# A change to a kernel

A Trainium2 kernel in Tile. Each change is traced through the code before it is run; then its result is given, and at the end why.

## The inputs

From the reference program:

~~~python
D_MODEL = 1024
BATCH = 1
SEQ = 512
DEPTH = 2
N_MIXERS = 2
BLOCK_Q = 128
EPS = 1e-6
FOX_HEADS = 16
FOX_HEAD_DIM = D_MODEL // FOX_HEADS
FOX_IN = 3 * D_MODEL + FOX_HEADS
FORGET_BIAS_INIT = 3.0
MLA_HEADS = 16
MLA_Q_RANK = 384
MLA_KV_RANK = 256
MLA_NOPE_DIM = 64
MLA_ROPE_DIM = 32
MLA_V_DIM = 64
MLA_QK_DIM = MLA_NOPE_DIM + MLA_ROPE_DIM
MLA_IN = MLA_Q_RANK + MLA_KV_RANK + MLA_ROPE_DIM
ROPE_THETA = 10000.0
N_GROUPS = 4
EXPERTS_PER_GROUP = 4
N_EXPERTS = N_GROUPS * EXPERTS_PER_GROUP
TOP_K_IN_GROUP = 2
D_EXPERT = 256
N_FOX_LAYERS = (DEPTH + 1) // 2
N_MLA_LAYERS = DEPTH // 2
kernel_name = "fox_mla_hier_moe_adaln_trunk"
~~~

The reference program's inputs, by name, type and shape:

~~~text
x: float32 [1, 512, 1024]
c: float32 [1, 1024]
positions: int32 [1, 512]
w_ada: float32 [2, 1024, 6144]
b_ada: float32 [2, 6144]
mix_norm: float32 [2, 1024]
ffn_norm: float32 [2, 1024]
fox_w_in: float32 [1, 1024, 3088]
fox_b_f: float32 [1, 16]
fox_q_norm: float32 [1, 64]
fox_k_norm: float32 [1, 64]
fox_w_out: float32 [1, 1024, 1024]
mla_w_in: float32 [1, 1024, 672]
mla_q_lat_norm: float32 [1, 384]
mla_kv_lat_norm: float32 [1, 256]
mla_w_uq: float32 [1, 384, 1536]
mla_w_ukv: float32 [1, 256, 2048]
mla_q_norm: float32 [1, 96]
mla_k_norm: float32 [1, 96]
mla_w_out: float32 [1, 1024, 1024]
moe_w_grp: float32 [2, 1024, 4]
moe_b_grp: float32 [2, 4]
moe_w_rt: float32 [2, 1024, 16]
moe_b_rt: float32 [2, 16]
moe_w_gate: float32 [2, 16, 1024, 256]
moe_w_up: float32 [2, 16, 1024, 256]
moe_w_down: float32 [2, 16, 256, 1024]
~~~

## The kernel

This version passes the check below. Parts that the changes do not touch are left out, as marked.

~~~python
import math
from contextlib import ExitStack
import numpy as np
import concourse.bass as bass
import concourse.tile as tile
from concourse import mybir
F32 = mybir.dt.float32
F32R = mybir.dt.float32r
BF16 = mybir.dt.bfloat16
I32 = mybir.dt.int32
AF = mybir.ActivationFunctionType
OP = mybir.AluOpType
# ... lines 13 to 15 left out
P = 128
D = 1024
S = 512
NT = S // P
KC = D // P
# ... lines 21 to 24 left out
N_EXP = 16
D_EXP = 256
CAP = 100
N_OVF = 10
FOX_LAG = 2
MLA_LAG = 4
QR, KVR, RD = 384, 256, 32
QKD = 96
THETA = 10000.0
XE, PLACE = 3, 4
MRAW2, MRAW3 = (2, 1), 2
NRAW, NSP = 8, 4
W0, W1, WE = ("fadg", "fadg"), ("ddgg", "ddgg"), "dddg"
GB = 16
NFIRST = 2
HPOOL = (1, 3)
# ... lines 41 to 46 stand in the diff
    def __init__(self, ctx, tc, io):
        self.ctx, self.tc, self.nc, self.io = ctx, tc, tc.nc, io
    def setup(self):
        ctx, tc, nc = self.ctx, self.tc, self.nc
        pool = lambda name, bufs=1, **k: ctx.enter_context(tc.tile_pool(name=name, bufs=bufs, **k))
        self.const = pool("const")
        self.small = pool("small", 2)
        self.wraw = pool("wraw", NRAW)
        self.wsp = pool("wsp", NSP)
        self.psum = pool("psum", 1, space=PSUM)
        self.dram = pool("dram", 1, space=DRAM)
        c = self.const
        jp = self.wraw.tile([P, P], I32, name="jp", tag="wraw")
        nc.gpsimd.iota(jp, pattern=[[1, P]], base=0, channel_multiplier=-1)
        self.ident = c.tile([P, P], F32, name="ident")
        nc.vector.tensor_scalar(self.ident, jp, 0.0, None, op0=OP.is_equal)
# ... lines 63 to 71 left out
        nc.vector.tensor_scalar(self.ranks[1], self.ranks[3], -2.0, 1.0, op0=OP.mult, op1=OP.add)
        nc.vector.memset(self.ranks[2], -1.0)
        self.prow = c.tile([P, 1], F32, name="prow")
        nc.gpsimd.iota(self.prow, pattern=[[0, 1]], base=0, channel_multiplier=1,
                       allow_small_or_imprecise_dtypes=True)
        self.first32 = c.tile([P, 1], F32, name="first32")
        nc.vector.tensor_reduce(self.first32, self.ident[:, 0:P:32], axis=AX.X, op=OP.add)
        self.eps = c.tile([P, 1], F32, name="eps")
        nc.vector.memset(self.eps, EPS)
    def ps(self, tag, shape=(P, 512)):
        bufs = {"mm": 2, "s": 2, "pt": 2, "pv": 1, "ad": 1}[tag]
        return self.psum.tile([P, 512], F32, name="ps_" + tag, tag=tag, bufs=bufs)
    def mm3(self, out, lhs, rhs, start, stop):
        mm = self.nc.tensor.matmul
        (lh, ll), (rh, rl) = lhs, rhs
        mm(out, lh, rh, start=start, stop=False)
        mm(out, lh, rl, start=False, stop=False)
        mm(out, ll, rh, start=False, stop=stop)
    def split(self, shape, src, name, eng=None, pool=None):
        hi, lo = (pool.tile(shape, F32R, name=name + a) if pool else
                  self.wsp.tile(shape, F32R, name=name + a, tag="w" + a) for a in "hl")
        self.nc.scalar.copy(hi, src)
        (eng or self.nc.vector).tensor_sub(lo, src, hi.bitcast(F32))
        return hi, lo
    def rsqrt(self, ssq, n, inv_n, name, add=None):
        nc, sm = self.nc, self.small
        y = sm.tile([P, n], F32, name="rsy" + name)
        nc.scalar.activation(y, ssq, AF.Ln, bias=self.eps if add is None else add, scale=inv_n)
        nc.scalar.activation(y, y, AF.Exp, scale=-0.5)
        v = sm.tile([P, n], F32, name="rsv" + name)
        nc.vector.tensor_scalar(v, ssq, inv_n, EPS if add is None else add, op0=OP.mult, op1=OP.add)
# ... lines 103 to 105 left out
        nc.vector.scalar_tensor_tensor(y, t, 1.5, y, op0=OP.add, op1=OP.mult)
# ... lines 107 to 111 left out
    def cond(self):
# ... lines 113 to 115 left out
        cs = c.tile([P, KC], F32, name="csil")
        nc.scalar.activation(cs, cc, AF.Silu)
        self.crep = c.tile([P, KC, 32], F32, name="crep")
        nc.vector.tensor_copy(self.crep, cs.unsqueeze(2).to_broadcast([P, KC, 32]))
    def ada_load(self, i, pair, k):
        out = []
        for u in range(2):
            w = self.wraw.tile([P, D], F32, name="wraw", tag="wraw")
            self.nc.sync.dma_start(w, _ap(self.io["w_ada"], i * D * 6 * D + k * P * 6 * D + (2 * pair + u) * D,
                                          [[6 * D, P], [1, D]]))
            out.append(w)
        return out
    def advance(self, work):
        while work:
            if next(work[0], self) is not self:
                return
            work.pop(0)
    def ada(self, i, pair, rows):
        nc, sm = self.nc, self.small
        bias, norm = (self.wraw.tile([P, 512], F32, name=f"ab{u}", tag="wraw") for u in range(2))
        nc.sync.dma_start(bias, _ap(self.io["b_ada"], i * 6 * D + pair * 2 * D, [[512, 4], [0, 32], [1, 512]]))
        if pair != 1:
            g0 = 64 if pair == 0 else 0
            src = self.io["mix_norm" if pair == 0 else "ffn_norm"]
            nc.sync.dma_start(norm[g0:g0 + 64], _ap(src, i * D, [[512, 2], [0, 32], [1, 512]]))
        p = self.ps("ad")
        nxt = self.ada_load(i, pair, 0)
        for k in range(KC):
            ws, nxt = nxt, self.ada_load(i, pair, k + 1) if k + 1 < KC else None
            for g in range(4):
                nc.tensor.matmul(p[32 * g:32 * g + 32, :], self.crep[:, k, :],
                                 ws[g // 2][:, (g % 2) * 512:(g % 2) * 512 + 512],
# ... lines 148 to 152 left out
        if pair != 1:
            r = out[g0:g0 + 64]
            nc.vector.scalar_tensor_tensor(r, r, 1.0, norm[g0:g0 + 64], op0=OP.add, op1=OP.mult)
        rows[i, pair] = self.dram.tile([4, 512], F32, name=f"arows{i}{pair}")
        nc.sync.dma_start(rows[i, pair], out[0:P:32, :])
    def ada_first(self, pool):
        nc = self.nc
        bias, norm = (pool.tile([P, 2, 256], F32, name=f"ab{u}") for u in range(2))
        for half in range(2):
            part = lambda name, u: _ap(self.io[name], u * D + half * 512, [[256, 2], [0, 32], [1, 256]])
# ... lines 163 to 166 left out
            for k in range(KC):
                w = self.wraw.tile([P, 2, 512], F32, name="wraw", tag="wraw")
                nc.sync.dma_start(w, _ap(self.io["w_ada"], k * P * 6 * D + half * 512, [[6 * D, P], [D, 2], [1, 512]]))
# ... lines 170 to 175 left out
            rows = pool.tile([P, 256], F32, name=f"arows{half}")
            nc.vector.tensor_add(rows, p, bias[:, half, :])
            r = rows[64:]
            nc.vector.scalar_tensor_tensor(r, r, 1.0, norm[64:, half, :], op0=OP.add, op1=OP.mult)
            t = self.ps("pt").rearrange("p (c r) -> p c r", c=4)[:, 0:2, :]
            for c in range(2):
                nc.tensor.transpose(t[:, c, :], rows[:, c * P:(c + 1) * P], self.ident)
# ... lines 183 to 185 left out
    def bcast(self, pool, rows, u, name):
        t = pool.tile([P, D], F32, name=name)
        self.nc.sync.dma_start(t[0:1, :], _ap(rows, u * D, [[0, 1], [1, D]]))
        self.nc.gpsimd.partition_broadcast(t, t[0:1, :])
        return t
    def rms(self, xt, junk, table=False):
# ... lines 192 to 211 left out
    def first_rows(self, pool, x, hT, begin):
# ... lines 213 to 215 left out
        for t in range(NT):
            xt = x[t]
# ... lines 218 to 223 left out
        for half in range(2):
# ... lines 225 to 234 left out
            begun = next(begin)
# ... lines 236 to 240 left out
            pair = tuple(pool.tile([P, 13, P], F32R, name=f"pt{x}{b}") for x in "hl")
# ... lines 242 to 261 left out
    def prob_T(self, pr, i, PT):
# ... lines 263 to 266 left out
        sl = (slice(None), slice(i, 4 * i + 1, 3), slice(None))
# ... lines 268 to 330 left out
    def fox_begin(self, hT, pool):
        nc = self.nc
        mm = nc.tensor.matmul
        ps = [self.ps("mm" if t < 2 else "s") for t in range(NT)]
        f = self.ps("ad")
        ws, wfs = {}, None
        def rows(t, ks):
# ... lines 338 to 360 left out
    def fox_weights(self, pr, units=range(4)):
        W = 3 * D + H
        out = []
        for u in units:
            raw = self.wraw.tile([P, 2, 3, P], F32, name="wraw", tag="wraw")
# ... lines 366 to 373 left out
        p = self.ps("mm")
# ... lines 375 to 377 left out
    def fox_norm(self, p, t, qn, V2, pool):
# ... lines 379 to 383 left out
        nc.vector.tensor_reduce(ssq, sq, axis=AX.X, op=OP.add)
# ... lines 385 to 388 left out
        nc.scalar.copy(V2[:, t, :, 0:HD], pv)
        nc.vector.tensor_sub(V2[:, t, :, HD:], pv, V2[:, t, :, 0:HD].bitcast(F32))
    def fox_stack(self, qn, g2, pool, slots):
        nc = self.nc
        QS, KH = (slots.tile([P, 2, 512], F32R, name=n, tag=n, bufs=2) for n in ("QS", "KH"))
        KL = pool.tile([P, 512], F32R, name="KL", tag="KL", bufs=2)
        for u in range(2):
# ... lines 396 to 398 left out
            for e in range(2):
                a = slice(e * HD, (e + 1) * HD)
                b = slice((1 - e) * HD, (2 - e) * HD)
                hi = (QS if u == 0 else KH)[:, e, :]
                nc.scalar.activation(hi[a, :], p[a, :], AF.Copy, scale=g2[a, u:u + 1])
                lo = QS[b, e, :] if u == 0 else KL[a, :]
                nc.vector.scalar_tensor_tensor(lo, p[a, :], g2[a, u:u + 1], hi[a, :].bitcast(F32),
# ... lines 406 to 409 left out
    def fox(self, hT, begun, oT, pool, slots, fills):
# ... lines 411 to 413 left out
        def proj(pr, product):
            qn = slots.tile([P, NT, 256], F32, name="qn", tag="qn", bufs=1)
            V2 = slots.tile([P, NT, 2, 2 * HD], F32R, name="V2", tag="V2", bufs=3)
# ... lines 417 to 420 left out
            yield self.fox_stack(qn, self.foxg, pool, slots), V2
        def attend(pr, st, fill):
            (QS, KH, KL), V2 = st
            for e in range(2):
                h = 2 * pr + e
                a = slice(e * HD, (e + 1) * HD)
                negc = pool.tile([P, 512], F32, name="negc", tag="negc", bufs=1)
                nc.sync.dma_start(negc, _ap(cumd, h * S, [[0, P], [1, S]]))
# ... lines 429 to 441 left out
        ps, f, early = begun
        cumd = self.forget(f, pool)
        state = {0: [x for x in proj(0, ps.__getitem__)][-1]}
        def steps():
            for pr in range(H // 2):
                nxt = None
                if pr + 1 < H // 2:
                    ws = self.fox_weights(pr + 1) if pr else early
                    nxt = proj(pr + 1, lambda t, ws=ws: self.fox_proj(ws, hT, t))
                    next(nxt)
                def fill(n, nxt=nxt, pr=pr):
# ... lines 453 to 456 left out
                    if n % 2 and pr > 0:
                        self.advance(fills)
                yield from attend(pr, state.pop(pr), fill)
        self.pipeline(steps(), FOX_LAG)
    def rope_tables(self, pool):
# ... lines 462 to 477 left out
        nc.vector.tensor_scalar(k, ang, 1.0 / (2 * math.pi), magic, op0=OP.mult, op1=OP.add)
        nc.vector.tensor_single_scalar(k, k, -magic, op=OP.add)
# ... lines 480 to 482 left out
        for cc in (c1, c2, c3):
            nc.vector.scalar_tensor_tensor(ang, k, -cc, ang, op0=OP.mult, op1=OP.add)
# ... lines 485 to 490 left out
        nc.vector.tensor_scalar(cos, cos, -1.0, math.pi / 2, op0=OP.mult, op1=OP.add)
        self.last_sin = nc.scalar.activation(cos, cos, AF.Sin)
        return cos, sin
    def mla_prep(self, tables, pool, tmp):
# ... lines 495 to 498 left out
        for u, name in enumerate(("mla_q_norm", "mla_k_norm")):
            sc = -(QKD ** -0.5) if u == 0 else 1.0
            row = tmp.tile([P, RD], F32, name=f"mgr{u}")
            nc.sync.dma_start(row, _ap(io[name], HD, [[0, P], [1, RD]]))
            if u == 0:
                nc.vector.tensor_single_scalar(row, row, sc, op=OP.mult)
# ... lines 505 to 508 left out
                nc.vector.tensor_single_scalar(col[0:HD, :], col[0:HD, :], sc, op=OP.mult)
            T = [pool.tile([P, NT, 2, half], F32, name=f"mt{u}{v}") for v in range(2)]
            gb = lambda a: row[:, a * half:(a + 1) * half].unsqueeze(1).to_broadcast([P, NT, half])
            nc.vector.tensor_mul(T[0][:, :, 0, :], cos, gb(0))
            nc.vector.tensor_mul(T[0][:, :, 1, :], cos, gb(1))
            nc.vector.scalar_tensor_tensor(T[1][:, :, 0, :], sin, -1.0, gb(1), op0=OP.mult, op1=OP.mult)
            nc.vector.tensor_mul(T[1][:, :, 1, :], sin, gb(0))
            out.append((T, col))
        return out
    def rope(self, pool, x, n, T, eng):
        half = RD // 2
        t = pool.tile([P, n, 2, half], F32, name="ropet", tag="ropet", bufs=1)
        eng.tensor_mul(t[:, :, 0, :], x[:, :, 1, :], T[1][:, :, 0, :])
# ... lines 522 to 528 stand in the diff
        shd = self.dram.tile([1, W], F32, name="shd")
        out = []
        for c0, n, per in ((0, QR, 2), (QR, KVR + RD, 3)):
            ps = self.ps("pv")
# ... lines 533 to 539 stand in the diff
                    nc.tensor.matmul(ps[g, :n], SH[:, k:k + 1].to_broadcast([P, 32]), raw[:, k - k0, :], start=(k < 4),
                                     stop=(k >= 4), tile_position=(0, k % 4 * 32), skip_group_check=True)
                raws.append((raw, k0, kn, n))
                if c0 == 0:
                    ws += self.gain_split(raws.pop(), G, self.wsp)
            r = self.small.tile([P, 512], F32, name="arows", bufs=1)
            nc.scalar.copy(r[:, :n], ps[:, :n])
            ps = self.ps("pv")
            nc.tensor.matmul(ps[0:1, :n], self.first32, r[:, :n], start=True, stop=True)
            nc.vector.tensor_copy(r[0:1, :n], ps[0:1, :n])
            nc.sync.dma_start(shd[:, c0:c0 + n], r[0:1, :n])
            out.append(ws or raws)
        return out, G, shd
    def gain_split(self, part, G, pool, **bufs):
        nc = self.nc
        raw, k0, kn, n = part
        hi, lo = (pool.tile([P, kn, n], F32R, name="wl" + a, tag="w" + a, **bufs) for a in "hl")
        for a in range(kn):
            g = G[:, k0 + a:k0 + a + 1]
            nc.scalar.activation(hi[:, a, :], raw[:, a, :], AF.Copy, scale=g)
# ... lines 560 to 566 stand in the diff
                    for n, r in (("cqT", QR), ("kvT", KVR)))
        kr = lat.tile([P, NT, RD], F32, name="kr")
        krs = lat.tile([P, NT], F32, name="krs")
# ... lines 570 to 578 stand in the diff
                nc.vector.tensor_sub(hT[1][sl], p, hT[0][sl].bitcast(F32))
            ri = lat.tile([P, 1], F32, name=f"xr{t}")
            junk = pool.tile([P, D], BF16, name="hj", tag="hj")
            nc.vector.tensor_copy(ri, self.rms(xt, junk, t == 0))
            rs.append(ri)
        for c0, n, dst, gname, rank in ((0, QR, cqT, "mla_q_lat_norm", QR),
                                        (QR, KVR + RD, kvT, "mla_kv_lat_norm", KVR)):
            gain = pool.tile([P, rank], F32, name="latg", tag="latg", bufs=2)
            nc.sync.dma_start(gain, _ap(io[gname], 0, [[0, P], [1, rank]]))
            shb = pool.tile([P, 384], F32, name="shb", tag="shb", bufs=2)
            nc.sync.dma_start(shb[:, :n], _ap(shd, c0, [[0, P], [1, n]]))
            ws = wq if c0 == 0 else [w for part in wkv for w in self.gain_split(part, G, pool, bufs=3)]
            for t in range(NT):
                ts = slice(t * P, t * P + P)
                p = self.ps("mm")
                for k in range(KC):
                    self.mm3(p[:, :n], [x[:, k, ts] for x in hT], ws[k], k == 0, k == KC - 1)
                pr = pool.tile([P, 384], F32, name="lpr", tag="lpr", bufs=2)
                nc.vector.scalar_tensor_tensor(pr[:, :n], p[:, :n], rs[t], shb[:, :n], op0=OP.mult, op1=OP.add)
# ... lines 598 to 610 left out
                for a in range(m):
                    nc.scalar.copy(dst[a][:, 0, ts], q[:, a, :])
                    nc.vector.tensor_sub(dst[a][:, 1, ts], q[:, a, :], dst[a][:, 0, ts].bitcast(F32))
        return cqT, kvT, kr, krs
    def mla_weights(self, g, eng):
# ... lines 616 to 618 left out
        for k0, kn in ((0, 2), (2, 1)):
            raw = self.wraw.tile([P, kn, 384], F32, name="wraw", tag="wraw")
            nc.sync.dma_start(raw, _ap(io["mla_w_uq"], k0 * P * WQ + g * 384, [[WQ, P], [P * WQ, kn], [1, 384]]))
            hi, lo = self.split([P, kn, 384], raw, "wq", eng)
            wq += [(hi[:, a, :], lo[:, a, :]) for a in range(kn)]
        raw = self.wraw.tile([P, 2, 512], F32, name="wraw", tag="wraw")
        nc.sync.dma_start(raw, _ap(io["mla_w_ukv"], g * 512, [[WK, P], [P * WK, 2], [1, 512]]))
        hi, lo = self.split([P, 2, 512], raw, "wkv", eng)
        return wq, [(hi[:, a, :], lo[:, a, :]) for a in range(2)]
    def mla_proj(self, ws, latents, Tq, t, qn, kn, V2, pool, eng, tag):
        nc, sm = self.nc, self.small
        cqT, kvT, kr, krs = latents
        wq, wk = ws
        half = RD // 2
        ts = slice(t * P, t * P + P)
        pq = self.ps("mm")
# ... lines 635 to 640 left out
        nc.scalar.copy(qn, pq[:, :384].rearrange("p (h d) -> p h d", d=QKD))
        nc.scalar.copy(V2[:, :, 0:HD], pk[:, :, HD:])
        nc.scalar.copy(kn[:, :, 0:HD], pk[:, :, 0:HD])
# ... lines 644 to 646 left out
        nc.scalar.activation(sq[:, :, QKD:], kn[:, :, 0:HD], AF.Square)
        ssq = sm.tile([P, 8], F32, name="ssq")
        nc.vector.tensor_reduce(ssq[:, 0:4], sq[:, :, 0:QKD], axis=AX.X, op=OP.add)
        nc.vector.tensor_reduce(ssq[:, 4:8], sq[:, :, QKD:], axis=AX.X, op=OP.add)
        nc.vector.tensor_scalar(ssq[:, 4:8], ssq[:, 4:8], krs[:, t:t + 1], None, op0=OP.add)
        r = self.rsqrt(ssq, 8, 1.0 / QKD, "q")
        eng.tensor_mul(qn, qn, r[:, 0:4].unsqueeze(2).to_broadcast([P, 4, QKD]))
        eng.tensor_mul(kn[:, :, 0:HD], kn[:, :, 0:HD], r[:, 4:8].unsqueeze(2).to_broadcast([P, 4, HD]))
        eng.tensor_mul(kn[:, :, HD:], kr[:, t, :].unsqueeze(1).to_broadcast([P, 4, RD]),
# ... lines 656 to 658 left out
    def mla(self, latents, prep, oT, pool, slots, fills):
        nc = self.nc
        kr = latents[2]
# ... lines 662 to 665 left out
        def proj(ws, engs, tag):
            out = [], [], []
            yield None
            for t in range(NT):
                qn = pool.tile([P, 4, QKD], F32, name="qn", tag="qn", bufs=8)
                kn = pool.tile([P, 4, QKD], F32, name="kn", tag="kn", bufs=8)
                if t % 2 == 0:
                    V4 = slots.tile([P, 2, 4, 2 * HD], F32R, name="V2", tag="V2", bufs=4)
                V2 = V4[:, t % 2]
                for a, b in zip(out, (qn, kn, V2)):
                    a.append(b)
                self.last_rope = self.mla_proj(ws, latents, Tq, t, qn, kn, V2, pool, engs[t % len(engs)], tag)
                yield None
            yield out
        def stack(st, hl):
            T = []
            for u, gain in enumerate((gq, gk)):
                p = self.ps("mm")
                for t in range(NT):
                    nc.tensor.transpose(p[:QKD, t * P:(t + 1) * P], st[u][t][:, hl, :], self.ident)
# ... lines 686 to 689 left out
                T.append((hi, lo))
# ... lines 691 to 695 left out
        def steps():
            for g in range(4):
                nxt = None
                if g < 3:
                    nxt = proj(weights.pop(g + 1), (nc.gpsimd,), "mm")
                    next(nxt)
                for hl in range(4):
                    h = 4 * g + hl
                    PT = PTs[h % len(PTs)]
                    for i in range(NT):
                        def first(i=i, h=h, hl=hl, g=g, nxt=nxt):
# ... lines 707 to 710 left out
                            if nxt and (hl, i) in POS:
                                next(nxt)
                                if (hl, i) == POS[-1]:
# ... lines 714 to 718 left out
                            if (hl, i) in FPOS:
                                self.advance(fills)
                            return r
                        def second(pr_, i=i, h=h, g=g, hl=hl, PT=PT):
# ... lines 723 to 736 left out
    def proj_out(self, pool, oS, wsrc, g1, x_in, after, finish):
# ... lines 738 to 742 left out
        for c in range(2):
            ws = []
            for u in range(4):
                raw = self.wraw.tile([P, 2, 512], F32, name="wraw", tag="wraw")
                nc.sync.dma_start(raw, _ap(wsrc, 2 * u * P * D + c * 512, [[D, P], [P * D, 2], [1, 512]]))
                ws.append(self.split([P, 2, 512], raw, "wo", nc.gpsimd if u % 2 else None))
            cs = slice(c * 512, (c + 1) * 512)
            for t in range(NT):
                p = self.ps("mm")
# ... lines 752 to 756 left out
                y = pool.tile([P, 512], F32, name="yo", tag="yo", bufs=2)
# ... lines 758 to 761 left out
    def moe_const(self):
# ... lines 763 to 774 left out
        nc.gpsimd.iota(self.i16, pattern=[[1, N_EXP]], base=0, channel_multiplier=0,
                       allow_small_or_imprecise_dtypes=True)
# ... lines 777 to 779 left out
        nc.gpsimd.iota(self.slot0, pattern=[[1, CAP]], base=0, channel_multiplier=0,
                       allow_small_or_imprecise_dtypes=True)
        row = c.tile([1, P], BF16, name="tokp")
        nc.gpsimd.iota(row, pattern=[[1, P]], base=0, channel_multiplier=0, allow_small_or_imprecise_dtypes=True)
        self.toks = []
        for sign, ones in ((-1.0, self.ranks[2]), (1.0, self.ranks[0])):
            base = c.tile([1, NT, N_EXP], BF16, name=f"tok{sign}")
# ... lines 787 to 790 left out
    def router_weights(self, layer, SH, G, pool):
        nc, io = self.nc, self.io
        NR = 4 + N_EXP
        raw = pool.tile([P, KC, NR], F32, name="wr")
# ... lines 795 to 809 left out
    def moe_token(self, x, G, SH, wr, lg, t, pool):
        nc = self.nc
        w, b = wr
        xT = pool.tile([P, KC, P], F32, name="xTr", tag="xTr", bufs=2)
# ... lines 814 to 820 left out
        rows = slice(t * P, (t + 1) * P)
# ... lines 822 to 825 left out
    def moe_last(self, x, G, SH, wr, lg, pool):
# ... lines 827 to 829 left out
        rows = slice(t * P, S)
# ... lines 831 to 833 left out
        for half in range(2):
            cs = slice(half * 512, half * 512 + 512)
            h.append(pool.tile([P, 512], F32, name="hh", tag="yo", bufs=2))
            xT = pool.tile([P, KC, P], F32, name="xTr", tag="xTr", bufs=2) if half else \
# ... lines 838 to 852 left out
        for half in range(2):
            cs = slice(half * 512, half * 512 + 512)
# ... lines 855 to 860 left out
    def dispatch(self, lg, mp, pool, tmp):
        nc = self.nc
        V = nc.vector
        T = lambda name, shape, dt=F32: pool.tile(list(shape), dt, name=name)
# ... lines 865 to 869 left out
        d, before = tmp.tile(b5, F32, name="rd"), T("rbf", [P, 5 * NT, 4])
# ... lines 871 to 881 left out
        before = before.rearrange("p (t g) j -> p t g j", t=NT)
        tok = lambda p: p[:, 0:NT * N_EXP].rearrange("p (t e) -> p t e", t=NT)
        diff, rest = tok(self.ps("pt")), tok(self.ps("pt"))
        own = lambda c, n: A[:, c:c + 1, :].to_broadcast([P, n, N_EXP])
        for out, tri, terms in ((diff, 1, self.toks[0]), (rest, 3, self.toks[1])):
            mm = [(out, a, b) for a, b in terms] + [(out, self.ranks[tri], A)]
            for c in range(NT):
                if c < NT - 1 and tri == 1:
                    mm.append((out[:, c + 1:, :], self.ranks[0], own(c, NT - 1 - c)))
                if c:
                    mm.append((out[:, 0:c, :], self.ranks[2 if tri == 1 else 0], own(c, c)))
            for n, (o, a, b) in enumerate(mm):
                nc.tensor.matmul(o, a, b, start=(n == 0), stop=(n == len(mm) - 1), skip_group_check=True)
        rk = mp.tile([P, NT, N_EXP], F32, name="rk1")
        V.tensor_mul(rk, diff, A)
        V.tensor_add(rk, rk, rest)
        yield rk
        cnt = self.ps("pt")[:, 0:N_EXP]
# ... lines 900 to 906 left out
        V.tensor_reduce(s, eg, axis=AX.X, op=OP.add)
# ... lines 908 to 911 left out
        m1, m2, oh, we = T("m1", b4), T("m2", b4), T("oh1", b44), T("we", b44)
        V.tensor_reduce(m1, le, axis=AX.X, op=OP.max)
        V.tensor_single_scalar(oh, ex, 0.5, op=OP.is_lt)
        V.scalar_tensor_tensor(we, oh, -3.0e38, le, op0=OP.mult, op1=OP.add)
# ... lines 916 to 918 left out
        V.tensor_single_scalar(m1, m2, 1.0, op=OP.add)
# ... lines 920 to 922 left out
        V.tensor_mul(we, oh, bc3(m1))
        V.scalar_tensor_tensor(oh, ex, 1.0, bc3(m2), op0=OP.is_equal, op1=OP.mult)
        V.tensor_add(we, we, oh)
# ... lines 926 to 930 left out
        ce = T("ce", [P, N_EXP])
        V.tensor_copy(ce, cnt)
        nt, tm, end = T("nt", [P, N_EXP]), T("ntm", [P, N_EXP]), mp.tile([P, N_EXP], F32, name="ovend")
        V.tensor_single_scalar(nt, ce, CAP + 0.5, op=OP.is_gt)
        for a in range(2, (S - 1) // CAP + 1):
            V.tensor_single_scalar(tm, ce, a * CAP + 0.5, op=OP.is_gt)
            V.tensor_add(nt, nt, tm)
        V.tensor_tensor_scan(end, self.one16, nt, 0.0, OP.mult, OP.add)
        base = mp.tile([P, N_EXP], F32, name="ovbase")
        V.tensor_sub(base, end, nt)
        novf = mp.tile([P, 1], I32, name="novf")
        V.tensor_copy(novf, end[:, N_EXP - 1:N_EXP])
        yield end, base, novf
    def slots(self, rk, aux, pool, name, bufs=1):
        nc = self.nc
        V = nc.vector
        oh = pool.tile([P, NT, CAP], BF16, name="oh", tag="oh" + name, bufs=bufs)
        V.tensor_tensor(oh, self.slot0.unsqueeze(1).to_broadcast([P, NT, CAP]),
                        rk.unsqueeze(2).to_broadcast([P, NT, CAP]), op=OP.is_equal)
        q = self.picked(oh, aux)
        gi = pool.tile([CAP, 1], I32, name="gi", tag="gi" + name, bufs=GB if bufs > 1 else 1)
        self.placed = V.tensor_single_scalar(gi, q[:, 0:1], S / 2, op=OP.add)
        return gi, self.weights(q[:, 1:], pool, name, bufs) if aux.shape[-1] > 1 else None, oh
    def picked(self, oh, aux):
        n = aux.shape[-1]
        q = self.ps("pv")
        for t in range(NT):
            self.nc.tensor.matmul(q[:CAP, 0:n], oh[:, t, :], aux[:, t, :], start=(t == 0), stop=(t == NT - 1))
        return q[:CAP, 0:n]
    def weights(self, parts, pool, name, bufs=1):
        w = pool.tile([CAP, 1], F32, name="sw", tag="sw" + name, bufs=bufs)
        self.nc.vector.tensor_reduce(w, parts, axis=AX.X, op=OP.add)
        return w
    def load_up(self, gate, up, pool):
        out = []
        for u in range(4):
            raw = pool.tile([P, 2, 512], F32, name="wraw")
            for b, w in enumerate((gate, up)):
                self.nc.sync.dma_start(raw[:, :, b * 256:(b + 1) * 256],
                                       w[u * 256:(u + 1) * 256, :].rearrange("(k p) f -> p k f", p=P))
            out.append(raw)
        return out
    def load_down(self, down, pool):
        out = []
        for u in range(2):
            raw = pool.tile([P, D], F32, name="wraw", kind=1)
            self.last_down = self.nc.sync.dma_start(raw, down[u * P:(u + 1) * P, :])
            out.append(raw)
        return out
    def moe_load(self, layer, ring, raws, downs):
        wg, wu, wd = (self.io[n] for n in ("moe_w_gate", "moe_w_up", "moe_w_down"))
        for e in range(N_EXP + 1):
            if e < N_EXP:
                raws.append(self.load_up(wg[layer, e], wu[layer, e], ring))
            if e > 0:
                downs.append(self.load_down(wd[layer, e - 1], ring))
            yield
    def split_down(self, raw, held=(None, None)):
        hi, lo = (p.tile([P, D], F32R, name="wd" + x, tag="wd" + x, bufs=2) for p, x in zip(self.wdp, "hl"))
        with self.after(held[0]):
            self.nc.scalar.copy(hi, raw)
        with self.after(held[1]):
            self.nc.vector.tensor_sub(lo, raw, hi.bitcast(F32))
        return hi, lo
    def expert_split(self, raws, eng=None, pool=None):
        return [self.split([P, 2, 512], r, "we", eng, pool) for r in raws]
    def after(self, ins):
        return self.tc.issue_after(ins.ins) if ins else ExitStack()
    def gather(self, gi, xe):
        return self.nc.gpsimd.indirect_dma_start(
            out=xe, out_offset=None, in_=self.hd, in_offset=bass.IndirectOffsetOnAxis(ap=gi, axis=0),
            bounds_check=S - 1, oob_is_err=True)
    def expert_in(self, xe, pool):
        nc = self.nc
        xT = tuple(pool.tile([P, KC, CAP], F32R, name="xT" + x, tag="xT" + x, bufs=2) for x in "hl")
        for half in range(2):
            p = self.ps("pt").rearrange("p (k t) -> p k t", k=4)[:, :, :CAP]
            for k in range(4):
                nc.tensor.transpose(p[:, k, :], xe[:, (half * 4 + k) * P:(half * 4 + k + 1) * P],
                                    self.ident[:CAP, :CAP])
            sl = (slice(None), slice(half * 4, half * 4 + 4), slice(None))
            h = nc.scalar.copy(xT[0][sl], p)
            l = nc.vector.tensor_sub(xT[1][sl], p, xT[0][sl].bitcast(F32))
        self.fed = h, l
        return xT
    def expert_up(self, ws, xT, w, pool):
        nc = self.nc
        p = self.ps("s")[:CAP]
        for k in range(KC):
            self.mm3(p, [x[:, k, :] for x in xT], [x[:, k % 2, :] for x in ws[k // 2]], k == 0, k == KC - 1)
        a = pool.tile([CAP, D_EXP], F32, name="sil", tag="sil", bufs=2)
# ... lines 1022 to 1028 stand in the diff
            nc.tensor.transpose(q[:, k, :], a[:, k * P:(k + 1) * P], self.ident[:CAP, :CAP])
        ws, parts = ws
        hT = pool.tile([P, 2, CAP], F32, name="hT", tag="hT", bufs=2)
        nc.scalar.copy(hT, q)
        hs = tuple(pool.tile([P, CAP], F32R, name="hs" + x, tag="hs" + x, bufs=2) for x in "hl")
        nc.scalar.copy(hs[0], q[:, 0, :])
        nc.vector.tensor_sub(hs[1], q[:, 0, :], hs[0].bitcast(F32))
        y = pool.tile([CAP, D], F32, name="ye", tag="ye", bufs=2)
        for c in range(2):
            cs = slice(c * 512, (c + 1) * 512)
            p = self.ps("mm")[:CAP]
# ... lines 1040 to 1053 stand in the diff
                self.gathered = self.gather(gi[e], xes[e])
        placed = []
        for e in range(PLACE):
            with self.after(placed[-2] if e > 1 else None):
                place(e, 1)
            placed.append(self.placed)
            if e < XE - 1:
                fetch(e)
        self.placed = placed[XE - 2]
        ep = yield
        q = self.ps("pv")[:CAP, 0:3 * PLACE].rearrange("p (e c) -> p e c", c=3)
        for e in range(PLACE):
            for t in range(NT):
                self.nc.tensor.matmul(q[:, e, :], oh[e][:, t, :], self.aux[:, t, e, 1:], start=(t == 0),
                                      stop=(t == NT - 1), skip_group_check=True)
        f = ep.tile([CAP, PLACE], F32, name="sw0")
        self.nc.vector.tensor_reduce(f, q, axis=AX.X, op=OP.add)
        for e in range(PLACE):
            w[e] = f[:, e:e + 1]
        ws = {0: []}
        for u, x in enumerate(W0[lay]):
            with self.after({"f": None, "a": self.last_add, "d": placed[XE - 2], "g": self.gathered}[x]):
                ws[0].append(self.split([P, 2, 512], raws[0][u], "we", None if x == "d" else self.nc.gpsimd))
        for e in range(N_EXP + 1):
            if e < N_EXP:
                while len(raws) < N_EXP and len(raws) < e + AHEAD or len(downs) <= e:
                    next(loads, None)
                if e not in ws:
                    ws[e] = [self.split([P, 2, 512], w, "we", self.nc.gpsimd if x == "g" else None)
                             for w, x in zip(raws[e], W1[lay] if e == 1 else WE)]
                fetch(e + XE - 1)
                place(e + PLACE)
                for a in ((0, 1) if e == 0 else (e + 1,)):
                    if a < N_EXP:
                        xT[a] = self.expert_in(xes[a], ep)
                if e == 0:
                    held = self.fed
# ... lines 1091 to 1097 stand in the diff
        V = nc.vector
        n = nc.values_load(novf[0:1, 0:1], min_val=0, max_val=N_OVF)
        with tc.If(n > 0):
            it = mp.tile([P, 1], F32, name="ovit")
            V.memset(it, 0.0)
            with tc.For_i(0, n, 1):
                T = lambda name, shape, dt=F32: mp.tile(list(shape), dt, name="ov" + name)
                m, ej, oh, off = T("m", [P, N_EXP]), T("e", [P, 1]), T("oh", [P, N_EXP]), T("off", [P, 1])
                V.tensor_scalar(m, end, it, None, op0=OP.is_le)
                V.tensor_reduce(ej, m, axis=AX.X, op=OP.add)
                ei = T("ei", [P, 1], I32)
                V.tensor_copy(ei, ej)
                V.tensor_scalar(oh, self.i16, ej, None, op0=OP.is_equal)
                V.tensor_mul(m, oh, base)
                V.tensor_reduce(off, m, axis=AX.X, op=OP.add)
                V.tensor_sub(off, it, off)
                V.tensor_scalar(off, off, float(CAP), float(CAP), op0=OP.mult, op1=OP.add)
                V.tensor_single_scalar(it, it, 1.0, op=OP.add)
                sel = T("sel", [P, NT, N_EXP])
                V.tensor_mul(sel, rk1, oh.unsqueeze(1).to_broadcast([P, NT, N_EXP]))
                rk = T("rk", [P, NT])
                V.tensor_reduce(rk, sel, axis=AX.X, op=OP.add)
                V.tensor_scalar(rk, rk, off, None, op0=OP.subtract)
                new, turn = T("new", [P, NT]), T("turn", [P, NT])
                V.tensor_single_scalar(new, rk, -0.5, op=OP.is_gt)
                V.tensor_scalar(turn, rk, CAP - S - 0.5, float(S), op0=OP.is_lt, op1=OP.mult)
                V.tensor_add(rk, rk, turn)
                pa = T("pa", [P, NT, 4, N_EXP])
                V.tensor_mul(pa, self.aux.rearrange("p t e c -> p t c e"),
                             oh.unsqueeze(1).unsqueeze(1).to_broadcast([P, NT, 4, N_EXP]))
                af = T("af", [P, NT, 4])
                V.tensor_reduce(af, pa, axis=AX.X, op=OP.add)
# ... lines 1130 to 1132 left out
                gi, w, _ = self.slots(rk, ab, mp, "v")
                ev = nc.values_load(ei[0:1, 0:1], engines=[mybir.EngineType.SP], min_val=0, max_val=N_EXP - 1)
                one = lambda a: a[layer][bass.ds(ev, 1)].rearrange("e k f -> (e k) f")
                ws = self.expert_split(self.load_up(one(io["moe_w_gate"]), one(io["moe_w_up"]), raw), None, sp)
                down = self.load_down(one(io["moe_w_down"]), raw)
                xe = xp.tile([CAP, D], F32, name="xe", tag="xe", bufs=XE)
                self.gather(gi, xe)
                a = self.expert_up(ws, self.expert_in(xe, mp), w, mp)
                self.expert_down(a, (down, self.split_down(down[0])), gi, g2, mp)
class Ring:
    def __init__(self, *slots):
        self.slots, self.at = list(slots), [0, 0]
    def tile(self, shape, dtype, name, kind=0):
        turn = self.slots[kind]
        pool, tag, bufs = turn[self.at[kind] % len(turn)]
        self.at[kind] += 1
        return pool.tile(shape, dtype, name=name, tag=tag, bufs=bufs)
def body(ctx, tc, io, out):
    K = Trunk(ctx, tc, io)
    nc = tc.nc
    K.setup()
# ... lines 1154 to 1160 left out
    rows = {}
    outs = lambda: [oo.pool.tile([P, 2, S], F32, name=f"oT{u}", tag="oT", bufs=4) for u in range(4)]
    two = lambda pool: tuple(pool.tile([P, KC, S], F32R, name="hT" + a) for a in "hl")
    x_in = x2
    for layer in range(2):
        if layer == 0:
            sl = Pool("slots0")
            hp = Pool("hT0")
            hT = two(hp.pool)
            with tc.tile_pool(name="nrm0", bufs=1) as nm:
                K.cond()
                tables = K.rope_tables(nm)
                xs = K.first_load(nm, x2)
                prep = K.mla_prep(tables, K.const, nm)
                begun = K.first_rows(nm, xs, hT, K.fox_begin(hT, nm))
            K.moe_const()
            oo = Pool("o0", "right")
            oT = outs()
            with tc.tile_pool(name="fox", bufs=1) as fp:
                K.fox(hT, begun, oT, fp, sl.pool, [K.ada(0, 1, rows), K.ada(0, 2, rows), K.ada(1, 0, rows)])
        else:
            oo = Pool("o1", "right")
            oT = outs()
            sl = Pool("slots1")
# ... lines 1185 to 1191 stand in the diff
            hT = two(hp.pool)
        K.split_o(oT, hT)
        mo = Pool(f"moe{layer}", "right")
        g2 = K.bcast(mo.pool, rows[layer, 2], 1, "g2")
        a, o, w = lambda tag, n: (sl.pool, tag, n), (oo.pool, "oT", 4), (K.wraw, "wraw", NRAW)
        if layer == 0:
            v, q, k = a("V2", 3), a("QS", 2), a("KH", 2)
            ring = Ring([v, a("qn", 1), o, o, o, v, w, w, w, w, w, w, w, w, o, v], [q, k, q, k])
        else:
            l, v = a("lt", 5), a("V2", 4)
            ring = Ring([l] * 5 + [w] * 8, [v] * 4 + [o] * 4)
        K.hd = K.dram.tile([S, D], F32, name=f"hd{layer}")
        K.xd = out.rearrange("b s d -> (b s) d") if layer else K.dram.tile([S, D], F32, name="xd")
        rt = Pool(f"rt{layer}", "right")
        g1 = rt.pool.tile([P, D], F32, name="g1")
        nc.sync.dma_start(g1, _ap(rows[layer, 1], 0, [[0, P], [1, D]]))
        SH2, G2 = K.bcast(rt.pool, rows[layer, 1], 1, "SH2"), K.bcast(rt.pool, rows[layer, 2], 0, "G2")
        wr = K.router_weights(layer, K.columns(rt.pool, rows[layer, 1], 1, "SH2c"),
                              K.columns(rt.pool, rows[layer, 2], 0, "G2c"), rt.pool)
        lg = mo.pool.tile([P, NT, 4 + N_EXP], F32, name="lg")
        K.proj_out(rt.pool, hT, io["mla_w_out" if layer else "fox_w_out"], g1, x_in,
                   lambda t, x: K.moe_token(x, G2, SH2, wr, lg, t, rt.pool),
                   lambda x: K.moe_last(x, G2, SH2, wr, lg, rt.pool))
        hp.close()
        mraw2 = Pool(f"mrawb{layer}")
        ring.slots[1] += [(mraw2.pool, "wraw", MRAW2[layer])] * MRAW2[layer]
        xe = Pool(f"xe{layer}")
        raws, downs = [], []
        loads = K.moe_load(layer, ring, raws, downs)
        for _ in range(NPRE):
# ... lines 1222 to 1228 stand in the diff
        rt.close()
        mraw3 = Pool(f"mrawc{layer}", "right")
        K.wdp = (xe.pool, mraw3.pool)
# ... lines 1232 to 1241 stand in the diff
        xe.close()
        mraw2.close()
        mraw3.close()
        mo.close()
        oo.close()
        sl.close()
        x_in = K.xd
_INS = ["x", "c", "positions", "w_ada", "b_ada", "mix_norm", "ffn_norm", "fox_w_in", "fox_b_f", "fox_q_norm",
        "fox_k_norm", "fox_w_out", "mla_w_in", "mla_q_lat_norm", "mla_kv_lat_norm", "mla_w_uq", "mla_w_ukv",
        "mla_q_norm", "mla_k_norm", "mla_w_out", "moe_w_grp", "moe_b_grp", "moe_w_rt", "moe_b_rt", "moe_w_gate",
        "moe_w_up", "moe_w_down"]
def kernel(**inputs):
# ... lines 1254 to 1257 left out
    for name in _INS:
        a = np.ascontiguousarray(inputs[name])
        arrays[f"in_{name}_dram"] = a
        io[name] = nc.dram_tensor(f"in_{name}_dram", a.shape, mybir.dt.from_np(a.dtype), kind="ExternalInput").ap()
    out = nc.dram_tensor("out_0_dram", (1, S, D), F32, kind="ExternalOutput").ap()
# ... lines 1263 to 1266 left out
~~~

## The check

Each version is built for the chip and then run in the instruction-level simulator with its race detector on. The run must end, and the outputs must be finite and agree with the reference within bounds. A version can fail by a data race, a semaphore race, a deadlock, NaN or inf, wrong values, a read of memory that it has not written, or a refusal by the build. The simulator fills memory that was never written with NaN and refuses most reads of bytes that still belong to an earlier tile. Tile gives a tile its slot at its first write; tiles of one tag take their slots in the order in which the code first writes them, while other ready work may be reordered; a deadlock over slots is found when the kernel is built. The race detector takes semaphore waits and drains, with what follows from them, as order. Queue order serves between TensorE's matmuls and transposes, except in the row-tile case below; on another engine it does not order a compute instruction's write after an earlier compute instruction's read, whatever the distance. It also counts as data races, when nothing orders them, two engines on one PSUM bank and 32-partition quadrant, reads included; two matmuls from different row tiles of one tiling mode into one bank and quadrant; and two Pool instructions in which different Q7 cores both read or both write the same 16 partitions, the cores being counted from each operand's start partition. A wait on an engine's compute instruction covers its earlier compute instructions. Most reads of SBUF or PSUM bytes last written under another tensor's name are refused, padding included.

## Change 1, to the kernel above

~~~diff
--- before.py
+++ after.py
@@ -41,6 +41,7 @@
 POS = ((0, 1), (0, 3), (1, 1), (1, 3))
 FPOS = ((1, 3), (2, 1), (2, 3), (3, 1), (3, 3))
 NPRE, AHEAD = 3, 3
+KEPT = (2, 0)
 def _ap(t, offset, ap):
     return bass.AP(tensor=t.tensor, offset=t.offset + offset, ap=ap)
 class Trunk:
@@ -522,7 +523,7 @@
         eng.tensor_mul(t[:, :, 1, :], x[:, :, 0, :], T[1][:, :, 1, :])
         eng.tensor_mul(x, x, T[0])
         return eng.tensor_add(x, x, t)
-    def mla_begin(self, rows):
+    def mla_begin(self, rows, ring):
         nc = self.nc
         W = QR + KVR + RD
         SH, G = self.columns(self.const, rows, 0, "SH1"), self.columns(self.const, rows, 1, "G1")
@@ -533,7 +534,8 @@
             raws, ws = [], []
             for k0 in range(0, KC, per):
                 kn = min(per, KC - k0)
-                raw = self.wraw.tile([P, kn, n], F32, name="wraw", tag="wraw")
+                raw = ring.tile([P, kn, n], F32, name="wraw") if c0 == 0 else \
+                    self.wraw.tile([P, kn, n], F32, name="wraw", tag="wraw")
                 nc.sync.dma_start(raw, _ap(self.io["mla_w_in"], k0 * P * W + c0, [[W, P], [P * W, kn], [1, n]]))
                 for k in range(k0, k0 + kn):
                     g = slice(k % 4 * 32, k % 4 * 32 + 32)
@@ -560,7 +562,7 @@
             nc.vector.scalar_tensor_tensor(lo[:, a, :], raw[:, a, :], g, hi[:, a, :].bitcast(F32),
                                            op0=OP.mult, op1=OP.subtract)
         return [(hi[:, a, :], lo[:, a, :]) for a in range(kn)]
-    def mla_latents(self, x, begun, lat, pool, slots, fills):
+    def mla_latents(self, x, kept, begun, lat, pool, slots, fills):
         nc, sm, io = self.nc, self.small, self.io
         (wq, wkv), G, shd = begun
         cqT, kvT = ([slots.tile([P, 2, 512], F32R, name=f"{n}{a}", tag="lt", bufs=5) for a in range(r // P)]
@@ -570,9 +572,17 @@
         hT = tuple(pool.tile([P, KC, S], F32R, name="xT" + a) for a in "hl")
         rs = []
         for t in range(NT):
-            self.advance(fills)
             xt = pool.tile([P, D], F32, name="xl", tag="xl", bufs=2)
             nc.sync.dma_start(xt, x[t * P:(t + 1) * P, :])
+            self.advance(fills)
+            for c in range(2):
+                cs = slice(c * 512, (c + 1) * 512)
+                p = self.ps("s")
+                mm = [(oh[:, t * P:(t + 1) * P], y[:, cs]) for oh, parts in kept for y in parts]
+                for n, (a, b) in enumerate(mm):
+                    nc.tensor.matmul(p, a, b, start=(n == 0), stop=(n == len(mm) - 1))
+                nc.vector.tensor_add(xt[:, cs], xt[:, cs], p)
+            nc.sync.dma_start(x[t * P:(t + 1) * P, :], xt)
             for half, p in self.transposed(xt):
                 sl = (slice(None), slice(half * 4, half * 4 + 4), slice(t * P, t * P + P))
                 nc.scalar.copy(hT[0][sl], p)
@@ -1022,7 +1032,7 @@
         nc.scalar.activation(a, p[:, 0:D_EXP], AF.Silu)
         nc.vector.scalar_tensor_tensor(a, a, w, p[:, D_EXP:], op0=OP.mult, op1=OP.mult)
         return a
-    def expert_down(self, a, ws, gi, g2, pool):
+    def expert_down(self, a, ws, gi, g2, pool, keep=False):
         nc = self.nc
         q = self.ps("ad")[:, 0:D_EXP].rearrange("p (k t) -> p k t", k=2)[:, :, :CAP]
         for k in range(2):
@@ -1040,14 +1050,28 @@
             self.mm3(p, hs, [x[:, cs] for x in parts], True, False)
             nc.tensor.matmul(p, hT[:, 1, :], ws[1][:, cs], start=False, stop=True)
             nc.vector.tensor_mul(y[:, cs], p, g2[:CAP, cs])
+        if keep:
+            parts = tuple(self.wraw.tile([CAP, D], F32R, name="yk" + x, tag="wraw") for x in "hl")
+            for c in range(2):
+                cs = slice(c * 512, (c + 1) * 512)
+                nc.scalar.copy(parts[0][:, cs], y[:, cs])
+                nc.vector.tensor_sub(parts[1][:, cs], y[:, cs], parts[0][:, cs].bitcast(F32))
+            return parts
         nc.gpsimd.indirect_dma_start(
             out=self.xd, out_offset=bass.IndirectOffsetOnAxis(ap=gi, axis=0), in_=y, in_offset=None,
             bounds_check=S - 1, oob_is_err=True, compute_op=OP.add)
-    def moe(self, lay, rk, g2, loads, raws, downs, xp):
-        gi, oh, w, xes, xT, mid = {}, {}, {}, {}, {}, {}
+    def moe(self, lay, rk, g2, loads, raws, downs, xp, kept):
+        gi, oh, w, xes, xT, mid, at = {}, {}, {}, {}, {}, {}, {}
+        if KEPT[lay]:
+            row = xp.tile([CAP, S], BF16, name="row")
+            self.nc.gpsimd.iota(row, pattern=[[1, S]], base=-S // 2, channel_multiplier=0,
+                                allow_small_or_imprecise_dtypes=True)
         def place(e, n=4):
             if e < N_EXP:
                 gi[e], w[e], oh[e] = self.slots(rk[:, :, e], self.aux[:, :, e, 0:n], xp, "", PLACE + 2)
+                if e >= N_EXP - KEPT[lay]:
+                    at[e] = xp.tile([CAP, 1], F32, name="at", tag="at", bufs=KEPT[lay])
+                    self.nc.vector.tensor_single_scalar(at[e], gi[e], -S / 2, op=OP.add)
         def fetch(e):
             if e < N_EXP:
                 xes[e] = xp.tile([CAP, D], F32, name="xe", tag="xe", bufs=XE)
@@ -1091,7 +1115,12 @@
                 mid[e] = self.expert_up(ws[e], xT[e], w[e], ep)
             if e > 0:
                 parts = self.split_down(downs[e - 1][0], held if e < 3 else (None, None))
-                self.expert_down(mid[e - 1], (downs[e - 1], parts), gi[e - 1], g2, ep)
+                k = self.expert_down(mid[e - 1], (downs[e - 1], parts), gi[e - 1], g2, ep, e - 1 in at)
+                if k:
+                    if not kept:
+                        to = self.wraw.tile([CAP, KEPT[lay], S], F32R, name="to", tag="wraw")
+                    self.nc.vector.tensor_scalar(to[:, len(kept), :], row, at[e - 1], None, op0=OP.is_equal)
+                    kept.append((to[:, len(kept), :], k))
         yield
     def overflow(self, layer, rk1, end, base, novf, g2, xp, mp, raw, sp):
         nc, tc, io = self.nc, self.tc, self.io
@@ -1185,7 +1214,7 @@
             with tc.tile_pool(name="lat", bufs=1) as lat:
                 with tc.tile_pool(name="mlh", bufs=1) as mh:
                     fills = [K.ada(1, 1, rows), K.ada(1, 2, rows)]
-                    latents = K.mla_latents(x_in, begun, lat, mh, sl.pool, fills)
+                    latents = K.mla_latents(x_in, kept, begun, lat, mh, sl.pool, fills)
                 with tc.tile_pool(name="mla", bufs=1) as mp:
                     K.mla(latents, prep, oT, mp, sl.pool, fills)
             hp = Pool("hT1")
@@ -1222,7 +1251,8 @@
             next(loads)
         route = K.dispatch(lg, mo.pool, xe.pool, rt.pool)
         rk = next(route)
-        work = K.moe(layer, rk, g2, loads, raws, downs, xe.pool)
+        kept = []
+        work = K.moe(layer, rk, g2, loads, raws, downs, xe.pool, kept)
         next(work)
         with K.after(K.placed):
             further = next(route)
@@ -1232,10 +1262,10 @@
         ring.slots[1 - layer] += [(mraw3.pool, "wraw", MRAW3)] * MRAW3
         with tc.tile_pool(name=f"ex{layer}", bufs=1, side="right") as ex:
             work.send(ex)
+            again = [u for u in ring.slots[0] + ring.slots[1] if u[0] in (sl.pool, oo.pool)]
             if layer == 0:
                 with K.after(K.last_down):
-                    begun = K.mla_begin(rows[1, 0])
-            again = [u for u in ring.slots[0] + ring.slots[1] if u[0] in (sl.pool, oo.pool)]
+                    begun = K.mla_begin(rows[1, 0], Ring(again))
             K.overflow(layer, rk, *further, g2, xe.pool, ex,
                        Ring([(mraw3.pool, "wraw", MRAW3)] * MRAW3, [(mraw2.pool, "wraw", MRAW2[layer])] * MRAW2[layer]),
                        Ring(again[:8]))
~~~

### Trace

1. Hunks in order.
 - `KEPT = (2, 0)`: experts 14 and 15 of layer 0.
 - `mla_begin(rows, ring)`: the four raw tiles of the `c0 == 0` half come from a `Ring`; the other half stays in `wraw`.
 - `mla_latents`: the `xt` load now precedes `advance`. Then come four matmuls per 512-column half into PSUM tag "s", a VectorE add into `xt`, and a DMA of `xt` back to `x`.
 - `expert_down`: with `keep`, two [100, 1024] F32R tiles in `wraw` replace the scatter.
 - `moe`: `row` (BF16 [100, 512]) and `at` (F32 [100, 1], 2 bufs) in the xe pool, and `to` (F32R [100, 2, 512]) in `wraw`.
 - Call sites: `kept` is passed on, and `again` is computed before `mla_begin`.

2. Is the one-hot right? `slots` writes `gi = q + S/2`. `at = gi - 256`, and `row` runs from `-S // 2` = -256 to 255. Every integer up to 256 in magnitude is exact in BF16. Token 0 gives at = -256, column 0; token 511 gives 255, column 511. `oh[:, t*P:(t+1)*P]` is [100 slots, 128 tokens] as the stationary operand and `y[:, cs]` is [100, 512] as the moving one. The product is [128, 512] and adds each slot's y to its token's row. A slot with weight zero adds zero, because `expert_up` multiplies by `w`. Repeated indices would simply be summed. The arithmetic agrees with the scatter.

3. Is the value precise? `parts[0]` is y rounded to F32R and `parts[1]` is y minus it, the same scheme as `split`. The one-hot is exactly 0 or 1. The mm list has 2 experts x 2 parts = 4 matmuls, with start on n=0 and stop on n=3, and all operands are F32R. Each output is 512 fp32, one bank. The group is alone in its tile, so `first_mm` clears no other group's bits, which is the accumulation rule on the Trainium skill's PSUM page.

4. Operand rules. `tensor_scalar(to..., row, at[e-1], None, is_equal)` reads SBUF BF16 and a per-partition F32 scalar, all from partition 0. `tensor_sub` has two SBUF inputs that both start in quadrant 0, so the mismatched-quadrant hang does not arise. `tensor_add(xt, xt, p)` has one PSUM input. GpSimd's `iota` writes SBUF only. Nothing is illegal.

5. Who writes the new bytes before they are read? `row` is written in full when `moe` first runs. `at[14]` and `at[15]` are written by `place(e + PLACE)` at e = 10 and 11 and read at e = 15 and 16; two bufs hold both. `yk` is written over c = 0, 1, all 1024 columns. `to[:, 0, :]` is written when `kept` is empty and `to[:, 1, :]` when it has length 1; `to` persists as a local. Matmuls read only the 100 written partitions. In layer 1 `at` is empty, `keep` is False, `k` is None, and `row` is never referenced.

6. Slots of `wraw`: size first. `yk` is 4096 bytes, `to` is 2*512*4 = 4096, and existing [P, D] tiles are 4096. No growth.

7. Slots of `wraw`: count. At e = 15 the `while ... len(downs) <= e` loop has exhausted the loads, so every ring tile precedes the kept ones. Expert 15's tiles are up-tiles 60..63, modulo 16 positions 12..15: w, w, o, v. Their splits stand before `expert_down` of expert 14. The order is then yk h, yk l, to, yk h, yk l: 5 slots. `mla_begin` takes k0 = 0, 3, 6 from `wraw` for the second half: 3 more. 5 + 3 = 8 = NRAW. Had the first half stayed in `wraw`, its four tiles would have wanted slots too, but they now go to the ring.

8. Can `mla_begin` take the ring slots? `again` for layer 0 is v, qn, o, o, o, v, o, v, q, k, q, k. The first four tiles, [P, 2, 384] = 3072 bytes, go to v, qn, o, o, each 4096 bytes. Earlier occupants are expert weights, freed by splits. `gain_split(raws.pop(), ...)` frees each in turn into `wsp`, whose four slots per tag take exactly four parts once expert 15's are read. `overflow` then takes a fresh `Ring(again[:8])`, which waits for these gain splits. The raws do not outlive `sl.close()`; those that do are in `wraw`, a root pool.

9. All 8 `wraw` slots are full when layer 1 begins, and `self.advance(fills)` at t = 0 runs `ada(1, 1)`, whose `bias` DMA wants a slot. Is this a cycle? The kept five are released by the matmuls of t = 3, which stand later in the code; the three wkv raws are released later still, in the second latent pass. So `bias` must wait for later code. What do those matmuls need? They need `xt` (tag xl, 2 bufs), PSUM "s", and the kept tiles. Rotation of `xl` needs the transposes, `rms`, the `tensor_add` and the write-back DMA of older rows.

10. Does any of that need ada? ada's printed tiles are `wraw`, PSUM "ad" and a DRAM row tile; pair 1 never writes `norm`. The t loop uses "s", the tiles of `transposed`, and `rms` tiles. `xt` of t = 1 is loaded after ada's DMAs in the text, but its tag is another one, and ready work may pass work that waits for a slot. No `wraw` first write occurs in the t loop outside ada, so the order within the tag blocks nothing there. After t = 3 five slots free: bias plus two pairs of weights is five. The wkv raws are then read by `gain_split` into mlh slots without a `wraw` tile. The printed lines form no cycle. The bodies of `transposed`, `rms` and ada's lines 148 to 152 are left out.

11. DRAM order. Row block t of `x` is loaded, added to, and written back. The add waits on the load's completion and the write on the add. Experts 0..13 and the overflow scatter into the same tile before, all tracked on `K.xd`. Blocks are disjoint across t. `proj_out` of layer 1 reads `x_in`, the same tile, after the write-back, so the residual carries the kept experts. `K.xd` is rebound to `out` later, while `x_in` keeps the old tile. Overflowed tokens of experts 14 and 15 still scatter, since `overflow` leaves `keep` at False.

12. `xt` after the add is read by the DMA, the transposes and `rms`; the write-back comes after both halves are added. PSUM "s" has two bufs, the matmul and the VectorE add are ordered by the tile dependency, and no bank is shared. The added stationary K = 100 starts at partition 0, so no row-tile pair arises.

13. Space. The xe pool of layer 0 grows by 1024 bytes plus two small `at` slots. The total cannot be formed from the printed lines. mlh and lat gain nothing.

14. Weighing. Values, operand rules and lifetimes close. The riskiest new access is ada's `bias` waiting on a full `wraw`. It is closed by the t-loop matmuls over `kept`, which need nothing from ada and free five slots. What remains is a hidden tag dependency there, which would be a build-time deadlock, or about 1 KiB too much in layer 0. The forecast is that the version passes.

Verdict before the run: it passes the check (chance of passing: 77 in 100).

### Result

The version passed the check.

## Why change 1 passed

A near version deadlocked:

~~~text
DeadlockException: Deadlock detected!
Tile wraw_6317 (needed by I-6318, InstDMACopy from kernel.py::538) is waiting for a slot of tag 'wraw' (without tag= or offset=, a tile's tag is its name) of pool 'wraw' (bufs=8); all of that tag's slots are held by wraw_6307, wraw_6312, ykh_6212, ykh_6246, ykl_6213, ykl_6247, yo_6214, yo_6248.
If the tiles on a line above must be live at the same time, raise bufs= for their tag or give some of them another tag.
  line 1290, in kernel: with tile.TileContext(nc, schedule_with_timeline_sim=True) as tc, ExitStack() as ctx:
~~~

From that version to this one (the hunks that bear on the fault; 5 others are left out):

~~~diff
--- before.py
+++ after.py
@@ -1050,13 +1051,11 @@
             nc.tensor.matmul(p, hT[:, 1, :], ws[1][:, cs], start=False, stop=True)
             nc.vector.tensor_mul(y[:, cs], p, g2[:CAP, cs])
-        if at is not None:
+        if keep:
             parts = tuple(self.wraw.tile([CAP, D], F32R, name="yk" + x, tag="wraw") for x in "hl")
-            oh = self.wraw.tile([CAP, S], F32R, name="yo", tag="wraw")
-            nc.vector.tensor_scalar(oh, self.row, at, None, op0=OP.is_equal)
             for c in range(2):
                 cs = slice(c * 512, (c + 1) * 512)
                 nc.scalar.copy(parts[0][:, cs], y[:, cs])
                 nc.vector.tensor_sub(parts[1][:, cs], y[:, cs], parts[0][:, cs].bitcast(F32))
-            return oh, parts
+            return parts
         nc.gpsimd.indirect_dma_start(
             out=self.xd, out_offset=bass.IndirectOffsetOnAxis(ap=gi, axis=0), in_=y, in_offset=None,
@@ -1117,6 +1116,10 @@
             if e > 0:
                 parts = self.split_down(downs[e - 1][0], held if e < 3 else (None, None))
-                k = self.expert_down(mid[e - 1], (downs[e - 1], parts), gi[e - 1], g2, ep, at.get(e - 1))
-                kept += [k] if k else []
+                k = self.expert_down(mid[e - 1], (downs[e - 1], parts), gi[e - 1], g2, ep, e - 1 in at)
+                if k:
+                    if not kept:
+                        to = self.wraw.tile([CAP, KEPT[lay], S], F32R, name="to", tag="wraw")
+                    self.nc.vector.tensor_scalar(to[:, len(kept), :], row, at[e - 1], None, op0=OP.is_equal)
+                    kept.append((to[:, len(kept), :], k))
         yield
     def overflow(self, layer, rk1, end, base, novf, g2, xp, mp, raw, sp):
~~~

The place most likely to break is the count of long-lived tiles in the eight-slot `wraw` pool. The kept tiles of experts 14 and 15 live until the matmuls over `kept` in layer 1. The three raws of the second half of `mla_begin` live until the later `gain_split(part, G, pool, bufs=3)`.

The near version took `ykh`, `ykl` and a separate `yo` for each kept expert, which is 6 tiles. With the 3 raws that makes 9 for `NRAW` = 8. Its message shows this: all slots are held by two each of `ykh`, `ykl`, `yo` and `wraw`, and `wraw_6317` waits, likely the third second-half raw.

The passing version writes both one-hots into one tile, `to = self.wraw.tile([CAP, KEPT[lay], S], F32R, name="to", tag="wraw")`, made only `if not kept`. The count is then 2 + 2 + 1 + 3 = 8.

The deciding rule, from the message and the check, is that tiles live together need as many slots of their tag. First-half raws are freed one by one by `ws += self.gain_split(raws.pop(), G, self.wsp)`, so the move to `Ring(again)` does not alter that peak. Whether `to` alone would have sufficed is not run. In layer 1, `bias` in `ada` can wait, because the matmuls over `kept` need nothing that the printed lines of `ada` make.

On a chip. No chip run of this version is shown, and a pass in the simulator leaves that open.

The trace in hindsight. The forecast was right. Step 7 decided it: five kept tiles plus three raws is 8, exactly `NRAW`, and the message confirms what one tile more does. Steps 9 and 10 rightly followed the full pool into layer 1. They rested on printed lines only, with `transposed`, `rms` and part of `ada` left out. The pass settles the doubts of step 14: no hidden tag dependency deadlocked, and the extra 1024 bytes of `row` fitted.

To carry over. When a change keeps tiles of a shared tag alive into a later phase, add every other tile of that tag that is live across the same span, compare the sum with `bufs`, and check that whatever next waits for a slot is not needed by the readers that free one.
